# A change to a kernel

A Trainium2 kernel in Tile for eight cores. Each change is traced through the code before it is run; then its result is given, and at the end why.

## The inputs

From the reference program:

~~~python
D_MODEL = 1024
BATCH = 1
SEQ = 512
DEPTH = 1
HEAD_DIM = 64
MOBA_HEADS = D_MODEL // (2 * HEAD_DIM)
DIFF_HEADS = D_MODEL // (4 * HEAD_DIM)
MOBA_WIDTH = MOBA_HEADS * HEAD_DIM
DIFF_QK_WIDTH = DIFF_HEADS * 2 * HEAD_DIM
DIFF_V_DIM = 2 * HEAD_DIM
DIFF_WIDTH = DIFF_HEADS * DIFF_V_DIM
MIX_WIDTH = MOBA_WIDTH + DIFF_WIDTH
IN_PROJ_WIDTH = 3 * MOBA_WIDTH + 2 * DIFF_QK_WIDTH + DIFF_WIDTH
MOBA_BLOCK = 256
MOBA_TOPK = 3
MOBA_QCHUNK = 32
DENSE_QBLOCK = 128
FFN_HIDDEN = ((8 * D_MODEL + 3 * 256 - 1) // (3 * 256)) * 256
ROPE_THETA = 10000.0
RMS_EPS = 1e-6
kernel_name = "hymba_moba_diffattn_swiglu"
_drawn_inputs = setup_float32
def setup_float32(seed: int = 0) -> dict:
    key = jax.random.key(0)
    ks = jax.random.split(key, 17)
    f32 = jnp.float32
    def nrm(k, shape, scale):
        return jax.random.normal(k, shape, f32) * scale
    def gain(k, shape):
        return 1.0 + 0.02 * jax.random.normal(k, shape, f32)
    L = DEPTH
    return {
        "x": jax.random.normal(ks[0], (BATCH, SEQ, D_MODEL), f32),
        "attn_norm": gain(ks[1], (L, D_MODEL)),
        "w_in": nrm(ks[2], (L, D_MODEL, IN_PROJ_WIDTH), D_MODEL ** -0.5),
        "moba_q_norm": gain(ks[3], (L, HEAD_DIM)),
        "moba_k_norm": gain(ks[4], (L, HEAD_DIM)),
        "diff_q_norm": gain(ks[5], (L, HEAD_DIM)),
        "diff_k_norm": gain(ks[6], (L, HEAD_DIM)),
        "lambda_q1": nrm(ks[7], (L, HEAD_DIM), 0.1),
        "lambda_k1": nrm(ks[8], (L, HEAD_DIM), 0.1),
        "lambda_q2": nrm(ks[9], (L, HEAD_DIM), 0.1),
        "lambda_k2": nrm(ks[10], (L, HEAD_DIM), 0.1),
        "diff_subln": gain(ks[11], (L, DIFF_V_DIM)),
        "w_out": nrm(ks[12], (L, MIX_WIDTH, D_MODEL), MIX_WIDTH ** -0.5),
        "ffn_norm": gain(ks[13], (L, D_MODEL)),
        "w_gate": nrm(ks[14], (L, D_MODEL, FFN_HIDDEN), D_MODEL ** -0.5),
        "w_up": nrm(ks[15], (L, D_MODEL, FFN_HIDDEN), D_MODEL ** -0.5),
        "w_down": nrm(ks[16], (L, FFN_HIDDEN, D_MODEL), FFN_HIDDEN ** -0.5),
    }
def setup_float32(seed=0):
    import zlib
    import numpy as np
    out = dict(_drawn_inputs(seed))
    spreads = {}
    factors = {'attn_norm': 2.757,
     'moba_q_norm': 8.0,
     'moba_k_norm': 8.0,
     'diff_q_norm': 4.857,
     'diff_k_norm': 4.754,
     'lambda_k1': 2.926,
     'lambda_q2': 7.528,
     'lambda_k2': 8.0,
     'diff_subln': 4.741,
     'ffn_norm': 4.152}
    for name, (base, spread) in spreads.items():
        noise = np.random.default_rng([zlib.crc32(name.encode()), seed]).standard_normal(out[name].shape)
        drawn = base * np.exp(spread * noise) if base else spread * noise
        out[name] = __import__('jax').numpy.asarray(drawn.astype(out[name].dtype))
    for name, factor in factors.items():
        out[name] = (out[name] * factor).astype(out[name].dtype)
    return out
def setup_inputs():
    return {k: jnp.asarray(v).astype(jnp.bfloat16) for k, v in setup_float32(0).items()}
~~~

## The kernel

This version passes the check below.

~~~python
import math
import ml_dtypes
import numpy as np
import concourse.bass as bass
from concourse import mybir
from concourse.kernels.custom_comms.operand import get_peer_info
from concourse.libnrt import ArmIdentity
BF = mybir.dt.bfloat16
F16 = mybir.dt.float16
F32 = mybir.dt.float32
ACT = mybir.ActivationFunctionType
ALU = mybir.AluOpType
AX = mybir.AxisListType
P = 128
EPS = 1e-6
GROUPS = [list(range(8))]
HALF = 1408
CHUNKS = [(0, 512), (512, 512), (1024, 384)]
ORDER = """
xp30:pe xp10:pe ssq0:act vaT:pe xp20:pe ga:dve xp00:pe xp21:pe xp11:pe xp31:pe xe02:dve ssqs:act xe01:act xp01:pe
xsT:pe xe00:act vqT:pe mse0:dve xe03:dve vsT:pe ssq1:act gs:dve projq0:pe gb:dve epsd0:pool projk0:pe cpq0:act xsE:dve
mse1:dve rot0q0:dve a2ax:pool epsd1:pool gotx:net sqq0:act sqk0:act pe1q0:pe pe1k0:pe lnq0:act rot1q0:dve cpk0:act
lnk0:act exq0:act ssqr:dve rot0k0:dve pe2q0:pe projk1:pe rot1k0:dve mse2:dve sqk1:act rs1:pool exk0:act mse3:dve
cpk1:act lam0:pool epsd2:pool epsd3:pool projq1:pe rs3:pool lam1:dve out1q0:dve cpq1:act pe2k0:pe pe1k1:pe sqq1:act
out0q0:dve rot1k1:dve rot0q1:dve outk0:dve v0:pe pe1q1:pe rot1q1:dve lam2:act S00:pe rot0k1:dve S10:pe rs0:pool
lnk1:act S11:pe M10:dve pe2k1:pe S01:pe exk1:act M11:dve outk1:dve lnq1:act pe2q1:pe ve0:act v1:pe exq1:act rs2:pool
M00:dve out1q1:dve E11:act out0q1:dve E00:act E10:act S12:pe lam3:pool S13:pe T11:pe M01:dve M12:dve S03:pe M13:dve
ve1:act M03:dve R11:dve E01:act E12:act v2:pe ve2:dve E13:act C11:dve T12:pe E03:act v3:pe T13:pe ve3:act T10:pe
R12:dve V11:pe C12:dve V12:pe C10:act R10:dve R03:dve C13:dve O11:dve S02:pe R13:dve V10:pe O12:act lam4:pool V13:pe
T00:pe D11:pool vbT:pe O10:act D12:pool M02:dve T01:pe T03:pe D10:dve R01:dve O13:act D13:dve E02:act T02:pe a2a1:pool
C01:dve C03:dve gf:dve C00:act V03:pe V00:pe R00:dve V01:pe C02:dve R02:dve O01:dve O03:dve zx0:pe D01:dve V02:pe
O00:act got1:net D03:pool D00:dve O02:act D02:dve cb1:dve a2a0:pool cb0:dve dsq2:dve dsq3:act got0:net zx1:pe dsq0:dve
dsq1:act warm:pe dmn:dve drs:act dn1:act dn3:dve dn0:dve mT:pe warm2:pe dn2:act dT:pe mE:dve opm1:pe opm0:pe dE:dve
opd0:pe silu:act hE0:dve opd1:pe g0a:pe sq20:act x2E0:dve sq21:act ss2:pe hE2:dve g0b:pe ssl:dve x2E1:dve swap:pool
"""
def input_shard_spec():
    return {
        "w_out": (None, None, "hbm"),
        "w_gate": (None, None, "hbm"),
        "w_up": (None, None, "hbm"),
        "w_down": (None, "hbm", None),
    }
def _tables():
    pos = np.arange(512, dtype=np.float64)
    inv = 1.0 / (10000.0 ** (np.arange(0, 64, 2) / 64.0))
    ang = inv[:, None] * pos[None, :]
    cos = np.tile(np.cos(ang), (4, 1))
    sin = np.tile(np.sin(ang), (4, 1))
    t16 = np.concatenate([cos[:, :256], sin[:, :256], cos[:, 256:], sin[:, 256:]], axis=1).astype(np.float16)
    perm = np.zeros((P, P))
    for b in range(2):
        for i in range(32):
            perm[b * 64 + 32 + i, b * 64 + i] = -1.0
            perm[b * 64 + i, b * 64 + 32 + i] = 1.0
    ones = np.ones((P, P))
    blk = np.zeros((P, P))
    blk[:64, :64] = 1.0 / 64
    blk[64:, 64:] = 1.0 / 64
    i = np.arange(P)
    mq = np.where(i[None, :] > i[:, None], -1e30, 0.0)
    tb = np.concatenate([ones, blk, perm, mq], axis=1).astype(ml_dtypes.bfloat16)
    sel = np.zeros((2, 2, P, P))
    for h in range(2):
        sel[h, h] = np.eye(P)
    sel = sel.transpose(2, 0, 1, 3).reshape(P, 4 * P).astype(ml_dtypes.bfloat16)
    return t16, tb, np.eye(P).astype(ml_dtypes.bfloat16), sel
class _Plan:
    def __init__(self):
        self.ops = {}
        self.then = {}
        self.insts = {}
    def add(self, name, eng, deps, fn, alloc=None, uses=()):
        self.ops[name] = dict(eng=eng if isinstance(eng, dict) else {eng[0]: eng[1]}, deps=list(deps), fn=fn,
                              alloc=alloc, uses=([alloc] if alloc else []) + list(uses))
    def arrive(self, name, t):
        self.ops[name] = dict(at=t, deps=[])
    def run(self, order):
        for item in order.split():
            name, eng = item.split(":")
            self.insts[name] = self.ops[name]["fn"](eng)
            for issue in self.then.get(name, ()):
                issue()
def _after(tc, inst, *deps):
    for d in deps:
        tc.add_manual_dep(
            inst.ins, d.ins.name,
            mybir.DependencyInfo(mybir.DependencyClass.Sync, mybir.DependencyReason.DATA), reason="order of loads")
def kernel(tc, ins, outs):
    nc = tc.nc
    with tc.manual_schedule():
        _body(tc, nc, ins, outs)
def _body(tc, nc, ins, outs):
    x = ins["x"][0]
    out = outs[0][0]
    t16_np, tb_np, id_np, sel_np = _tables()
    t16_d = nc.inline_tensor(t16_np, name="t16")
    tb_d = nc.inline_tensor(tb_np, name="tb")
    id_d = nc.inline_tensor(id_np, name="idt")
    sel_d = nc.inline_tensor(sel_np, name="sel")
    with (
        tc.sbuf_pool(name="wts", bufs=1) as wp,
        tc.sbuf_pool(name="acts", bufs=1) as ap_,
        tc.sbuf_pool(name="work", bufs=3) as wk,
        tc.psum_pool(name="ps", bufs=8) as pp,
    ):
        def bank(name, dt=F32):
            return pp.tile([P, 2048 // (4 if dt == F32 else 2)], dt, name=name, tag="bank")
        idt = wp.tile([P, P], BF, name="idt")
        ident = idt[:]
        xt = [ap_.tile([P, 1024], BF, name=f"x{t}") for t in range(2)]
        xs = ap_.tile([P, 256], BF, name="xs")
        nc.scalar.dma_start(out=idt[:], in_=id_d[:, :])
        nc.scalar.dma_start(out=xt[1][:], in_=x[P:2 * P, :])
        nc.scalar.preload_act_table_set("natural_log_exp_and_others")
        nc.sync.dma_start(out=xt[0][:], in_=x[0:P, :])
        va = wp.tile([8, P], BF, name="va")
        nc.gpsimd.dma_start(out=va[:], in_=ins["attn_norm"][0].rearrange("(k p) -> k p", p=P))
        dummy = wp.tile([P, 512], BF, name="dummy")
        nc.vector.memset(dummy[:], 0.0)
        pid = nc.sync.partition_id()
        off64 = nc.sync.snap(pid * 64)
        srow = nc.sync.snap((pid // 4) * 128 + 256)
        scol = nc.sync.snap((pid % 4) * 256)
        vs = wp.tile([2, P], BF, name="vs")
        apid = nc.scalar.partition_id()
        acol = nc.scalar.snap((apid % 4) * 256)
        nc.scalar.dma_start(out=vs[:], in_=ins["attn_norm"][0][bass.ds(acol, 256)].rearrange("(k p) -> k p", p=P))
        nc.sync.dma_start(out=xs[:], in_=x[bass.ds(srow, P), bass.ds(scol, 256)])
        w3 = ins["w_in"][0].rearrange("(k p) e -> p k e", p=P)
        wraw = wp.tile([P, 8, 448], BF, name="wraw")
        def load_w(dst, seg):
            return nc.sync.dma_start(out=wraw[:, :, dst:dst + 64], in_=w3[:, :, seg * 512:(seg + 1) * 512][:, :, bass.ds(off64, 64)])
        t16 = wp.tile([P, 2, 2, 256], F16, name="t16")
        tb = wp.tile([P, 4, P], BF, name="tb")
        for dst, seg in ((0, 0), (64, 3), (128, 1), (192, 4)):
            load_w(dst, seg)
        vq = wp.tile([2, P], BF, name="vq")
        nc.gpsimd.dma_start(out=vq[0:1, 0:64], in_=ins["moba_q_norm"][0:1, :])
        nc.gpsimd.dma_start(out=vq[0:1, 64:128], in_=ins["diff_q_norm"][0:1, :])
        nc.gpsimd.dma_start(out=vq[1:2, 0:64], in_=ins["moba_k_norm"][0:1, :])
        nc.gpsimd.dma_start(out=vq[1:2, 64:128], in_=ins["diff_k_norm"][0:1, :])
        nc.sync.dma_start(out=t16[:, 0], in_=t16_d[:, 0:512].rearrange("p (a b) -> p a b", a=2))
        nc.sync.dma_start(out=tb[:].rearrange("p a b -> p (a b)"), in_=tb_d[:, :])
        ones, blk, perm, mq = (tb[:, i, :] for i in range(4))
        vb = wp.tile([5, P], BF, name="vb")
        lv = wp.tile([P, 4, 64], BF, name="lv")
        nc.sync.dma_start(out=vb[4:5, :], in_=ins["diff_subln"][0:1, :])
        for i, nm in enumerate(("lambda_q1", "lambda_k1", "lambda_q2", "lambda_k2")):
            nc.sync.dma_start(out=lv[:, i, :], in_=ins[nm][0:1, :].broadcast_to([P, 64]))
        xr = ap_.tile([P, 512], BF, name="xr")
        sel = wp.tile([P, 2, P], BF, name="sel")
        wo = wp.tile([P, 8, 512], BF, name="wo")
        wo_d = ins["w_out"][0].rearrange("(k p) e -> p k e", p=P)
        wg = wp.tile([P, 8, HALF], BF, name="wg")
        wu = wp.tile([P, 8, HALF], BF, name="wu")
        wd = wp.tile([P, 11, 1024], BF, name="wd")
        wd_d = ins["w_down"][0].rearrange("(k p) e -> p k e", p=P)
        off128 = nc.sync.snap((pid // 2) * 128)
        mine = nc.sync.snap((pid % 2) * 512)
        other = nc.sync.snap(512 - (pid % 2) * 512)
        selo = nc.sync.snap((pid % 2) * 256)
        def late_loads(first):
            ld = load_w(256, 2)
            _after(tc, ld, *first)
            nc.sync.dma_start(out=wraw[:, :, 320:448], in_=w3[:, :, 2560:3072][:, :, bass.ds(off128, 128)])
            nc.sync.dma_start(out=t16[:, 1], in_=t16_d[:, 512:1024].rearrange("p (a b) -> p a b", a=2))
            nc.sync.dma_start(out=vb[0:4, :], in_=ins["ffn_norm"][0][bass.ds(mine, 512)].rearrange("(k p) -> k p", p=P))
            nc.sync.dma_start(out=xr[:], in_=x[bass.ds(off128, P), bass.ds(mine, 512)])
            nc.sync.dma_start(out=sel[:].rearrange("p a b -> p (a b)"), in_=sel_d[:, bass.ds(selo, 256)])
            for k in (4, 0):
                nc.sync.dma_start(out=wo[:, k:k + 4, :], in_=wo_d[:, k:k + 4, :])
            gu_load(0, 0, 0)
            gu_load(0, 0, 1)
            gu_load(1, 0, 0)
        def gu_load(c, half, i):
            lo, n = CHUNKS[c]
            src = ins[("w_gate", "w_up")[i]][0][bass.ds(other if half else mine, 512), lo:lo + n]
            return nc.sync.dma_start(out=(wg, wu)[i][:, 4 * half:4 * half + 4, lo:lo + n], in_=src.rearrange("(k p) e -> p k e", p=P))
        def wd_load(k0, k1, lo, n):
            return nc.sync.dma_start(out=wd[:, k0:k1, lo:lo + n], in_=wd_d[:, k0:k1, lo:lo + n])
        vt = ap_.tile([P, 4, 192], BF, name="vt")
        qz = [ap_.tile([P, 512], F16, name=f"qz{m}") for m in range(2)]
        nc.vector.memset(qz[0][64:128, :], 0.0)
        nc.vector.memset(qz[1][0:64, :], 0.0)
        mh = wp.tile([P, 4], F32, name="mh")
        nc.vector.memset(mh[:], -0.5)
        pw = bank("pw")
        for i in range(5):
            nc.tensor.matmul(pw[:], lhsT=dummy[:, 0:P], rhs=dummy[:], start=True, stop=True)
        PIECES = [(0, 256), (256, 256), (512, 256), (768, 128), (896, 128)]
        DIRECT = 5
        ya = [wo[:, :, 0:256], wo[:, :, 256:512], wraw[:, :, 0:256]]
        ya += [wraw[:, :, 256:384], ap_.tile([P, 8, 128], BF, name="ya4")[:]]
        STORES = [(0, 1), (1, 2), (2, 3), (3, 5)]
        rx = ap_.tile([P, 8, 256], F16, name="rx")
        rq8 = ap_.tile([P, 8, 1], F32, name="rq8")
        rom = ap_.tile([P, 8, 64], BF, name="rom")
        rod = ap_.tile([P, 8, 128], BF, name="rod")
        hTr = ap_.tile([P, 4, P], BF, name="hTr")
        ssr = ap_.tile([P, 1], F32, name="ssr")
        arms = [ArmIdentity(k, n=128) for k in range(128)]
        place = {a.logical: a.pa for a in arms}
        opened = tc.collective(replica_groups=GROUPS, shared_outs=[rx[:], rq8[:], rom[:], rod[:], hTr[:], ssr[:]], sems=5)
        cc = opened.__enter__()
        plan = _Plan()
        add = plan.add
        B = {}
        for nm, t in (("x0", 2.85), ("x1", 3.8), ("xs", 4.0), ("vs", 4.9), ("wq", 5.4), ("wk", 6.9), ("t16a", 7.3), ("tb", 7.7), ("fifo", 6.7),
                      ("wv", 10.9), ("t16b", 11.4), ("va", 3.1), ("vq", 4.8), ("vb", 11.4), ("lv", 8.2), ("xr", 12.5)):
            plan.arrive(nm, t)
        def E(e):
            return nc.vector if e == "dve" else nc.gpsimd
        def scaled(e, dst, src, s):
            if e == "act":
                return nc.scalar.activation(dst, src, ACT.Copy, scale=s)
            return nc.vector.tensor_scalar(out=dst, in0=src, scalar1=s, scalar2=None, op0=ALU.mult)
        def take(name, dt=F32):
            B[name] = bank(name.split(".")[0], dt)
            return B[name]
        ga = wp.tile([P, 8], F32, name="ga")
        add("vaT", ("pe", 0.05), ["va"], lambda e: nc.tensor.transpose(take("pv", BF)[:, 0:8], va[:], ident[0:8, 0:8]), alloc="pv")
        add("ga", ("dve", 0.07), ["vaT"], lambda e: nc.vector.tensor_scalar(
            out=ga[:], in0=B["pv"][:, 0:8], scalar1=1.0 / 16, scalar2=None, op0=ALU.mult), uses=["pv"])
        gb = wp.tile([P, 2], F32, name="gb")
        def f_gb(e):
            nc.vector.tensor_scalar(out=gb[:, 0:1], in0=B["pgb"][:, 0:1], scalar1=0.125, scalar2=None, op0=ALU.mult)
            nc.vector.tensor_copy(gb[:, 1:2], B["pgb"][:, 1:2])
        add("vqT", ("pe", 0.05), ["vq"], lambda e: nc.tensor.transpose(take("pgb", BF)[:, 0:2], vq[:], ident[0:2, 0:2]), alloc="pgb")
        add("gb", ("dve", 0.14), ["vqT"], f_gb, uses=["pgb"])
        gf = wp.tile([P, 5], F32, name="gf")
        def f_gf(e):
            nc.vector.tensor_copy(gf[:, 0:4], B["pgf"][:, 0:4])
            nc.vector.tensor_scalar(out=gf[:, 4:5], in0=B["pgf"][:, 4:5], scalar1=0.8, scalar2=None, op0=ALU.mult)
        add("vbT", ("pe", 0.05), ["vb"], lambda e: nc.tensor.transpose(take("pgf", BF)[:, 0:5], vb[:], ident[0:5, 0:5]), alloc="pgf")
        add("gf", ("dve", 0.14), ["vbT"], f_gf, uses=["pgf"])
        gsub = gf[:, 4:5]
        xT = ap_.tile([P, 8, 256], F16, name="xT")
        xsend = ap_.tile([P, 256], F16, name="xsend")
        qsend = ap_.tile([P, 1], F32, name="qsend")
        ss = ap_.tile([P, 4], F32, name="ss")
        mse = ap_.tile([P, 4], F32, name="mse")
        rs = ap_.tile([P, 4], F32, name="rs")
        epsd = ap_.tile([P, 4, P], BF, name="epsd")
        def f_ssq(t):
            def f(e):
                sq = wk.tile([P, 1024], BF, name="sqx")
                if e == "act":
                    nc.scalar.activation(sq[:], xt[t][:], ACT.Square, accum_out=ss[:, t:t + 1])
                else:
                    nc.vector.scalar_tensor_tensor(out=sq[:], in0=xt[t][:], scalar=1.0, in1=xt[t][:], op0=ALU.mult, op1=ALU.mult, accum_out=ss[:, t:t + 1])
            return f
        def f_xp(h, j, t):
            def f(e):
                if t == 0:
                    take(f"pt.{h}{j}", BF)
                for i in range(2):
                    k = 2 * j + i
                    nc.tensor.transpose(
                        B[f"pt.{h}{j}"][:, i * 512 + t * P:i * 512 + (t + 1) * P], xt[2 * h + t][:, k * P:(k + 1) * P], ident)
            return f
        def f_xe(h, j):
            def f(e):
                for i in range(2):
                    k = 2 * j + i
                    scaled(e, xT[:, k, :], B[f"pt.{h}{j}"][:, i * 512:i * 512 + 256], ga[:, k:k + 1])
            return f
        def f_mse(t):
            return lambda e: nc.vector.tensor_scalar(
                out=mse[:, t:t + 1], in0=ss[:, t:t + 1], scalar1=1.0 / (1024 * 256), scalar2=EPS / 256, op0=ALU.mult, op1=ALU.add)
        def f_epsd(t):
            return lambda e: E(e).tensor_scalar(out=epsd[:, t, :], in0=ident, scalar1=mse[:, t:t + 1], scalar2=EPS, op0=ALU.mult, op1=ALU.mult)
        def f_rs(t):
            return lambda e: nc.gpsimd.tensor_tensor(out=rs[:, t:t + 1], in0=mse[:, t:t + 1], in1=mh[:, 0:1], op=ALU.pow)
        for t in range(2):
            add(f"ssq{t}", {"act": 1.04, "dve": 1.14}, [f"x{t}"], f_ssq(t))
        for t in range(4):
            add(f"mse{t}", ("dve", 0.07), [f"ssq{t}" if t < 2 else "ssqr"], f_mse(t))
            add(f"epsd{t}", ("pool", 0.34), [f"mse{t}"], f_epsd(t))
            add(f"rs{t}", ("pool", 0.5), [f"mse{t}"], f_rs(t))
        for j in range(4):
            b = f"pt.0{j}"
            add(f"xp{j}0", ("pe", 0.2), ["x0"], f_xp(0, j, 0), alloc=b)
            add(f"xp{j}1", ("pe", 0.2), ["x1", f"xp{j}0"], f_xp(0, j, 1), uses=[b])
            add(f"xe0{j}", {"dve": 0.52, "act": 0.72}, [f"xp{j}1", "ga"], f_xe(0, j), uses=[b])
        gs = wp.tile([P, 2], F32, name="gs")
        send = []
        def f_xsT(e):
            pt = take("ptx", BF)
            for i in range(2):
                nc.tensor.transpose(pt[:, i * P:(i + 1) * P], xs[:, i * P:(i + 1) * P], ident)
        def f_xsE(e):
            for i in range(2):
                send.append(scaled(e, xsend[:, i * P:(i + 1) * P], B["ptx"][:, i * P:(i + 1) * P], gs[:, i:i + 1]))
        def f_ssqs(e):
            sq = wk.tile([P, 256], BF, name="sqs", bufs=1)
            acc = qsend[:]
            if e == "act":
                i = nc.scalar.activation(sq[:], xs[:], ACT.Square, accum_out=acc)
            else:
                i = nc.vector.scalar_tensor_tensor(out=sq[:], in0=xs[:], scalar=1.0, in1=xs[:], op0=ALU.mult, op1=ALU.mult, accum_out=acc)
            send.append(i)
        def f_a2ax(e):
            inc = cc.remote_dma_broadcast_einops(rx[:], xsend[:], remote_sem=cc.sems[0], repeat="R p f -> S p R f")
            inc += cc.remote_dma_broadcast_einops(rq8[:], qsend[:], remote_sem=cc.sems[0], repeat="R p f -> S p R f")
            cc.wait_inc(cc.sems[0], inc, acquire=[rx[:], rq8[:]])
            late_loads(send)
        add("vsT", ("pe", 0.05), ["vs"], lambda e: nc.tensor.transpose(take("pvs", BF)[:, 0:2], vs[:], ident[0:2, 0:2]), alloc="pvs")
        add("gs", ("dve", 0.07), ["vsT"], lambda e: nc.vector.tensor_scalar(
            out=gs[:], in0=B["pvs"][:, 0:2], scalar1=1.0 / 16, scalar2=None, op0=ALU.mult), uses=["pvs"])
        add("xsT", ("pe", 0.2), ["xs"], f_xsT, alloc="ptx")
        add("xsE", {"dve": 0.4, "act": 0.5}, ["xsT", "gs"], f_xsE, uses=["ptx"])
        add("ssqs", {"dve": 0.34, "act": 0.4}, ["xs"], f_ssqs)
        add("a2ax", ("pool", 0.5), ["xsE", "ssqs"], f_a2ax)
        add("gotx", ("net", 2.35), ["a2ax", "fifo"], lambda e: None)
        add("ssqr", ("dve", 0.08), ["gotx"], lambda e: nc.vector.tensor_reduce(
            out=ss[:, 2:4], in_=rq8[:].rearrange("p (t j) o -> p t (j o)", t=2), axis=AX.X, op=ALU.add))
        XDEP = [[f"xe0{j}" for j in range(4)], ["gotx"]]
        def x_moving(h, k):
            if h == 0:
                return xT[:, k, :]
            return rx[:, k // 2:8:4, (k % 2) * P:(k % 2 + 1) * P]
        def x_rows(t, k):
            if t < 2:
                return xT[:, k, t * P:(t + 1) * P]
            return rx[:, 4 * (t - 2) + k // 2, (k % 2) * P:(k % 2 + 1) * P]
        kT = ap_.tile([P, 512], F16, name="kT")
        T = {}
        def f_proj(n, h):
            lo = {"q": 0, "k": 128}[n]
            def f(e):
                pq = take(f"pq.{n}{h}")
                for k in range(8):
                    nc.tensor.matmul(pq[:, 0:256] if h == 0 else pq[:, 0:256].rearrange("p (a b) -> p a b", a=2), lhsT=wraw[:, k, lo:lo + P], rhs=x_moving(h, k), start=(k == 0), stop=(k == 7))
            return f
        def f_cp(n, h):
            def f(e):
                T["g", n, h] = wk.tile([P, 256], F16, name="qg", bufs=4)
                g = gb[:, 0:1] if n == "q" else gb[:, 1:2]
                nc.scalar.activation(T["g", n, h][:], B[f"pq.{n}{h}"][:, 0:256], ACT.Copy, scale=g)
            return f
        def f_sq(n, h):
            def f(e):
                T["s", n, h] = wk.tile([P, 256], BF, name="sqq", bufs=4)
                nc.scalar.activation(T["s", n, h][:], B[f"pq.{n}{h}"][:, 0:256], ACT.Square)
            return f
        def f_rot(n, h, i):
            def f(e):
                T[i, n, h] = wk.tile([P, 256], F16, name=f"rot{i}", bufs=4)
                E(e).tensor_tensor(out=T[i, n, h][:], in0=T["g", n, h][:], in1=t16[:, h, i, :], op=ALU.mult)
            return f
        def f_pe1(n, h):
            def f(e):
                pm = take(f"pm.{n}{h}")
                nc.tensor.matmul(pm[:, 0:256], lhsT=ones, rhs=epsd[:, 2 * h:2 * h + 2, :].rearrange("p a b -> p (a b)"), start=True, stop=False)
                nc.tensor.matmul(pm[:, 0:256], lhsT=blk, rhs=T["s", n, h][:], start=False, stop=True)
            return f
        def f_pe2(n, h):
            def f(e):
                pr = take(f"pr.{n}{h}")
                nc.tensor.matmul(pr[:, 0:256], lhsT=ident, rhs=T[0, n, h][:], start=True, stop=False)
                nc.tensor.matmul(pr[:, 0:256], lhsT=perm, rhs=T[1, n, h][:], start=False, stop=True)
            return f
        def f_ln(n, h):
            def f(e):
                T["r", n, h] = wk.tile([P, 256], F32, name="rq", bufs=4)
                nc.scalar.activation(T["r", n, h][:], B[f"pm.{n}{h}"][:, 0:256], ACT.Ln)
            return f
        def f_ex(n, h):
            return lambda e: nc.scalar.activation(T["r", n, h][:], T["r", n, h][:], ACT.Exp, scale=-0.5)
        def f_out(n, h, p0, m, d):
            return lambda e: nc.vector.tensor_tensor(
                out=d[p0:p0 + m, h * 256:(h + 1) * 256], in0=B[f"pr.{n}{h}"][p0:p0 + m, 0:256], in1=T["r", n, h][p0:p0 + m, :], op=ALU.mult)
        for h in range(2):
            for n in "qk":
                b, c, d = f"pq.{n}{h}", f"pm.{n}{h}", f"pr.{n}{h}"
                add(f"proj{n}{h}", ("pe", 0.95 if h == 0 else 1.06), ["w" + n] + XDEP[h], f_proj(n, h), alloc=b)
                add(f"cp{n}{h}", ("act", 0.36), [f"proj{n}{h}", "gb"], f_cp(n, h), uses=[b])
                add(f"sq{n}{h}", ("act", 0.26), [f"proj{n}{h}"], f_sq(n, h), uses=[b])
                for i in range(2):
                    add(f"rot{i}{n}{h}", {"dve": 0.2, "pool": 0.63}, [f"cp{n}{h}", "t16a" if h == 0 else "t16b"], f_rot(n, h, i))
                add(f"pe1{n}{h}", ("pe", 0.27), [f"sq{n}{h}", f"epsd{2 * h}", f"epsd{2 * h + 1}", "tb"], f_pe1(n, h), alloc=c)
                add(f"pe2{n}{h}", ("pe", 0.27), [f"rot0{n}{h}", f"rot1{n}{h}", "tb"], f_pe2(n, h), alloc=d)
                add(f"ln{n}{h}", ("act", 0.26), [f"pe1{n}{h}"], f_ln(n, h), uses=[c])
                add(f"ex{n}{h}", ("act", 0.31), [f"ln{n}{h}"], f_ex(n, h))
                if n == "q":
                    add(f"out1q{h}", ("dve", 0.33), [f"ex{n}{h}", f"pe2{n}{h}"], f_out(n, h, 64, 64, qz[1]), uses=[d])
                    add(f"out0q{h}", ("dve", 0.33), [f"ex{n}{h}", f"pe2{n}{h}"], f_out(n, h, 0, 64, qz[0]), uses=[d])
                else:
                    add(f"outk{h}", ("dve", 0.33), [f"ex{n}{h}", f"pe2{n}{h}"], f_out(n, h, 0, P, kT), uses=[d])
        def f_v(t):
            def f(e):
                pv_ = take(f"pvv.{t}")
                for k in range(8):
                    nc.tensor.matmul(pv_[:, 0:192], lhsT=x_rows(t, k), rhs=wraw[:, k, 256:448], start=(k == 0), stop=(k == 7))
            return f
        def f_ve(t):
            def f(e):
                scaled(e, vt[:, t, :], B[f"pvv.{t}"][:, 0:192], rs[:, t:t + 1])
            return f
        for t in range(4):
            add(f"v{t}", ("pe", 0.8), ["wv"] + XDEP[t // 2], f_v(t), alloc=f"pvv.{t}")
            add(f"ve{t}", {"act": 0.3, "dve": 0.33}, [f"v{t}", f"rs{t}"], f_ve(t), uses=[f"pvv.{t}"])
        so = [ap_.tile([P, 8, 64], BF, name="som"), ap_.tile([P, 8, 128], BF, name="sod")]
        ro = [rom, rod]
        VT, DV = [vt[:, :, 0:64], vt[:, :, 64:192]], [64, 128]
        def f_S(m, t):
            def f(e):
                w = (t + 1) * P
                s = take(f"s.{m}{t}")
                nc.tensor.matmul(s[:, 0:w], lhsT=qz[m][:, t * P:w], rhs=kT[:, 0:w], start=True, stop=False)
                nc.tensor.matmul(s[:, t * P:w], lhsT=ident, rhs=mq, start=False, stop=True)
            return f
        def f_M(m, t):
            def f(e):
                w = (t + 1) * P
                T["nm", m, t] = wk.tile([P, 1], F32, name="nm", bufs=8)
                nc.vector.tensor_reduce(out=T["nm", m, t][:], in_=B[f"s.{m}{t}"][:, 0:w], axis=AX.X, op=ALU.max, negate=True)
            return f
        def f_E(m, t):
            def f(e):
                w = (t + 1) * P
                T["sm", m, t] = wk.tile([P, 1], F32, name="sm", bufs=8)
                T["p", m, t] = wk.tile([P, 512], BF, name="pb", bufs=8)
                return nc.scalar.activation(T["p", m, t][:, 0:w], B[f"s.{m}{t}"][:, 0:w], ACT.Exp, bias=T["nm", m, t][:], accum_out=T["sm", m, t][:])
            return f
        def f_T(m, t):
            def f(e):
                pt = take(f"ptp.{m}{t}", BF)
                for k in range(t + 1):
                    nc.tensor.transpose(pt[:, k * P:(k + 1) * P], T["p", m, t][:, k * P:(k + 1) * P], ident)
            return f
        def f_C(m, t):
            def f(e):
                w = (t + 1) * P
                T["pT", m, t] = wk.tile([P, 512], BF, name="pT", bufs=8)
                src = B[f"ptp.{m}{t}"][:, 0:w]
                if e == "act":
                    nc.scalar.copy(T["pT", m, t][:, 0:w], src)
                else:
                    nc.vector.tensor_copy(T["pT", m, t][:, 0:w], src)
            return f
        def f_R(m, t):
            def f(e):
                T["rc", m, t] = wk.tile([P, 1], F32, name="rc", bufs=8)
                nc.vector.reciprocal(T["rc", m, t][:], T["sm", m, t][:])
            return f
        def f_V(m, t):
            def f(e):
                po = take(f"po.{m}{t}")
                for k in range(t + 1):
                    nc.tensor.matmul(po[:, 0:DV[m]], lhsT=T["pT", m, t][:, k * P:(k + 1) * P], rhs=VT[m][:, k, :], start=(k == 0), stop=(k == t))
            return f
        def f_O(m, t):
            def f(e):
                return scaled(e, so[m][:, 2 * t, :], B[f"po.{m}{t}"][:, 0:DV[m]], T["rc", m, t][:])
            return f
        def f_D(m, t):
            def f(e):
                dst, src = so[m][:, 2 * t + 1, :], so[m][:, 2 * t, :]
                return nc.scalar.copy(dst, src) if e == "act" else E(e).tensor_copy(dst, src)
            return f
        for m in (1, 0):
            for t in range(4):
                w = (t + 1) * P
                n = f"{m}{t}"
                hs = range(t // 2 + 1)
                add("S" + n, ("pe", 0.066 + w / 1950), [f"out{m}q{t // 2}"] + [f"outk{h}" for h in hs], f_S(m, t), alloc="s." + n)
                add("M" + n, ("dve", 0.07 + w / 960), ["S" + n], f_M(m, t), uses=["s." + n])
                add("E" + n, ("act", 0.24 + w / 1200), ["M" + n], f_E(m, t), uses=["s." + n])
                add("T" + n, ("pe", 0.066 * (t + 1)), ["E" + n], f_T(m, t), alloc="ptp." + n)
                add("C" + n, {"dve": 0.07 + w / 1920, "act": 0.15 + w / 1200}, ["T" + n], f_C(m, t), uses=["ptp." + n])
                add("V" + n, ("pe", 0.066 * (t + 1)), ["C" + n] + [f"ve{k}" for k in range(t + 1)], f_V(m, t), alloc="po." + n)
                add("R" + n, ("dve", 0.08), ["E" + n], f_R(m, t))
                add("O" + n, {"act": 0.25 if m else 0.2, "dve": 0.26 if m else 0.2}, ["V" + n, "R" + n], f_O(m, t), uses=["po." + n])
                add("D" + n, {"pool": 0.3, "dve": 0.12, "act": 0.2}, ["O" + n], f_D(m, t))
        def paced(at, gates, *loads):
            def issue():
                for i, load in enumerate(loads):
                    ld = load()
                    if not i:
                        _after(tc, ld, *[plan.insts[g] for g in gates])
            plan.then.setdefault(at, []).append(issue)
        def gul(*a):
            return lambda: gu_load(*a)
        paced("a2a1", [f"{w}1{t}" for t in range(4) for w in "OD"], gul(1, 0, 1))
        paced("a2a0", [f"{w}0{t}" for t in range(4) for w in "OD"], gul(0, 1, 0), gul(0, 1, 1), gul(1, 1, 0), gul(1, 1, 1))
        paced("swap", ["ssl"], gul(2, 0, 0), gul(2, 0, 1), gul(2, 1, 0), gul(2, 1, 1),
              lambda: wd_load(0, 6, 0, 512), lambda: wd_load(6, 11, 0, 512), lambda: wd_load(0, 11, 512, 256),
              lambda: wd_load(0, 11, 768, 256))
        def a2a(m):
            inc = cc.remote_dma_broadcast_einops(ro[m][:], so[m][:], remote_sem=cc.sems[1 + m], rearrange="R p S f -> S p R f")
            cc.wait_inc(cc.sems[1 + m], inc, acquire=[ro[m][:]])
        for m in (1, 0):
            add(f"a2a{m}", ("pool", 0.5), [f"{w}{m}{t}" for t in range(4) for w in "OD"] + (["gotx"] if m else ["got1"]), lambda e, m=m: a2a(m))
            add(f"got{m}", ("net", 1.7 if m else 1.35), [f"a2a{m}"], lambda e: None)
        lp = ap_.tile([P, 2, 64], F32, name="lp")
        ls = ap_.tile([P, 2], F32, name="ls")
        le = ap_.tile([P, 2], F32, name="le")
        nlam = ap_.tile([P, 1], F32, name="nlam")
        lam0 = 0.8 - 0.6 * math.exp(0.0)
        add("lam0", ("pool", 0.4), ["lv"], lambda e: nc.gpsimd.tensor_tensor(out=lp[:], in0=lv[:, 0:4:2, :], in1=lv[:, 1:4:2, :], op=ALU.mult))
        add("lam1", ("dve", 0.2), ["lam0"], lambda e: nc.vector.tensor_reduce(out=ls[:], in_=lp[:], axis=AX.X, op=ALU.add))
        add("lam2", ("act", 0.1), ["lam1"], lambda e: nc.scalar.activation(le[:], ls[:], ACT.Exp))
        add("lam3", ("pool", 0.2), ["lam2"], lambda e: nc.gpsimd.tensor_tensor(out=nlam[:], in0=le[:, 1:2], in1=le[:, 0:1], op=ALU.subtract))
        add("lam4", ("pool", 0.2), ["lam3"], lambda e: nc.gpsimd.tensor_scalar(out=nlam[:], in0=nlam[:], scalar1=-lam0, scalar2=None, op0=ALU.add))
        mT = ap_.tile([P, 8, P], BF, name="mT")
        cb = ap_.tile([P, 4, P], F32, name="cb")
        dss = ap_.tile([P, 4], F32, name="dss")
        drs = ap_.tile([P, 4], F32, name="drs")
        dn = ap_.tile([P, 4, P], BF, name="dn")
        def f_cb(i):
            return lambda e: nc.vector.scalar_tensor_tensor(
                out=cb[:, 2 * i:2 * i + 2, :], in0=rod[:, 4 * i + 1:4 * i + 4:2, :], scalar=nlam[:], in1=rod[:, 4 * i:4 * i + 4:2, :],
                op0=ALU.mult, op1=ALU.add)
        for i in range(2):
            add(f"cb{i}", ("dve", 0.4), ["got1", "lam4"], f_cb(i))
        def f_dsq(j):
            def f(e):
                jk = wk.tile([P, P], F32, name="jk", bufs=4)
                if e == "act":
                    nc.scalar.activation(jk[:], cb[:, j, :], ACT.Square, accum_out=dss[:, j:j + 1])
                else:
                    nc.vector.scalar_tensor_tensor(out=jk[:], in0=cb[:, j, :], scalar=1.0, in1=cb[:, j, :], op0=ALU.mult, op1=ALU.mult, accum_out=dss[:, j:j + 1])
            return f
        def f_drs(e):
            nc.scalar.activation(drs[:], drs[:], ACT.Ln)
            nc.scalar.activation(drs[:], drs[:], ACT.Exp, scale=-0.5)
        def f_dT(e):
            pt = take("ptd", BF)
            for j in range(4):
                nc.tensor.transpose(pt[:, j * P:(j + 1) * P], dn[:, j, :], ident)
        def f_mT(e):
            pt = take("ptm", BF)
            for i in range(4):
                nc.tensor.transpose(pt[:, i * P:(i + 1) * P], rom[:, 2 * i:2 * i + 2, :].rearrange("p a b -> p (a b)"), ident)
        def f_mE(e):
            src = B["ptm"][:, 0:512].rearrange("p (a b) -> p a b", a=4)
            if e == "act":
                nc.scalar.copy(mT[:, 0:4, :], src)
            else:
                nc.vector.tensor_copy(mT[:, 0:4, :], src)
        for j in range(4):
            add(f"dsq{j}", {"dve": 0.2, "act": 0.3}, [f"cb{j // 2}"], f_dsq(j))
            add(f"dn{j}", {"dve": 0.2, "act": 0.26}, ["drs"], lambda e, j=j: scaled(e, dn[:, j, :], cb[:, j, :], drs[:, j:j + 1]))
        add("dmn", ("dve", 0.07), [f"dsq{j}" for j in range(4)], lambda e: nc.vector.tensor_scalar(
            out=drs[:], in0=dss[:], scalar1=1.0 / 128, scalar2=EPS, op0=ALU.mult, op1=ALU.add))
        add("drs", ("act", 0.34), ["dmn"], f_drs)
        add("silu", ("act", 1.28), ["drs"], lambda e: nc.scalar.preload_act_table_set("silu_and_others"))
        add("warm2", ("pe", 0.53), ["mT"], lambda e: [f_warm(e) for i in range(2)], uses=["pw2"])
        add("dT", ("pe", 0.26), ["warm2"] + [f"dn{j}" for j in range(4)], f_dT, alloc="ptd")
        add("dE", {"dve": 0.4, "act": 0.58}, ["dT", "gf"], lambda e: scaled(
            e, mT[:, 4:8, :], B["ptd"][:, 0:512].rearrange("p (a b) -> p a b", a=4), gsub), uses=["ptd"])
        add("mT", ("pe", 0.26), ["got0", "warm"], f_mT, alloc="ptm")
        add("mE", {"dve": 0.33, "act": 0.58}, ["mT"], f_mE, uses=["ptm"])
        def f_warm(e):
            nc.tensor.matmul(B["pw2"][:], lhsT=dummy[:, 0:P], rhs=dummy[:], start=True, stop=True)
        def f_warm0(e):
            take("pw2")
            for i in range(3):
                f_warm(e)
        add("warm", ("pe", 0.8), ["a2a0"], f_warm0, alloc="pw2")
        started = {}
        def f_zx(n):
            def f(e):
                po = take(f"po{n}")
                nc.tensor.matmul(po[:, 0:256], lhsT=dummy[:, 0:P], rhs=dummy[:, 0:256], start=True, stop=False)
                for i in range(2):
                    fb = 2 * n + i
                    nc.tensor.matmul(po[:, i * P:(i + 1) * P], lhsT=xr[:, fb * P:(fb + 1) * P], rhs=ident, start=False, stop=False)
            return f
        def f_op(n, lo):
            def f(e):
                started[n] = started.get(n, 0) + 1
                for i in range(2):
                    fb = 2 * n + i
                    for k in range(lo, lo + 4):
                        nc.tensor.matmul(B[f"po{n}"][:, i * P:(i + 1) * P], lhsT=wo[:, k, fb * P:(fb + 1) * P], rhs=mT[:, k, :],
                                         start=False, stop=started[n] == 2 and i == 1 and k == lo + 3)
            return f
        for n in range(2):
            add(f"zx{n}", ("pe", 0.27), ["xr"], f_zx(n), alloc=f"po{n}")
            add(f"opm{n}", ("pe", 0.53), ["mE", f"zx{n}"], f_op(n, 0), uses=[f"po{n}"])
            add(f"opd{n}", ("pe", 0.53), ["dE", f"zx{n}"], f_op(n, 4), uses=[f"po{n}"])
        hT = ap_.tile([P, 4, P], BF, name="hT")
        x2T = ap_.tile([P, 4, P], BF, name="x2T")
        sq2 = ap_.tile([P, 4, P], BF, name="sq2")
        ssl = ap_.tile([P, 1], F32, name="ssl")
        r2 = ap_.tile([P, 1], F32, name="r2")
        def f_hE(k0):
            def f(e):
                src = B[f"po{k0 // 2}"][:, 0:256]
                if e == "dve":
                    return nc.vector.tensor_tensor(
                        out=hT[:, k0:k0 + 2, :], in0=src.rearrange("p (a b) -> p a b", a=2),
                        in1=gf[:, k0:k0 + 2].unsqueeze(2).broadcast_to([P, 2, P]), op=ALU.mult)
                for i in range(2):
                    inst = nc.scalar.activation(hT[:, k0 + i, :], src[:, i * P:(i + 1) * P], ACT.Copy, scale=gf[:, k0 + i:k0 + i + 1])
                return inst
            return f
        def f_x2E(n):
            def f(e):
                src = B[f"po{n}"][:, 0:256].rearrange("p (a b) -> p a b", a=2)
                if e == "act":
                    nc.scalar.copy(x2T[:, 2 * n:2 * n + 2, :], src)
                else:
                    nc.vector.tensor_copy(x2T[:, 2 * n:2 * n + 2, :], src)
            return f
        def f_sq2(n):
            return lambda e: nc.scalar.activation(
                sq2[:, 2 * n:2 * n + 2, :], B[f"po{n}"][:, 0:256].rearrange("p (a b) -> p a b", a=2), ACT.Square)
        def f_ss2(e):
            pss = take("pss")
            for k in range(4):
                nc.tensor.matmul(pss[:, 0:1], lhsT=sq2[:, k, :], rhs=ones[:, 0:1], start=(k == 0), stop=(k == 3))
        def f_swap(e):
            for arm in tc.SwitchCoreId(engines=[mybir.EngineType.Pool], n=128):
                to = get_peer_info(arm.pa, place[arm.logical ^ 1])
                back = get_peer_info(place[arm.logical ^ 1], arm.pa)
                for sem, dst, src in ((cc.sems[3], hTr, hT), (cc.sems[4], ssr, ssl)):
                    cc.remote_dma(dst[:], src[:], remote_sem=sem, pid=to.peer_pid, routing_id=to.peer_routing_id, dma_engine_mask=to.peer_dma_mask)
                    cc.wait_inc(sem, back.peer_dma_mask.bit_count(), acquire=[dst[:]])
        def f_g0(lo):
            def f(e):
                for i in range(2):
                    if lo == 0:
                        take(f"gu{i}")
                    for k in range(lo, lo + 2):
                        nc.tensor.matmul(B[f"gu{i}"][:], lhsT=hT[:, k, :], rhs=(wg, wu)[i][:, k, 0:512], start=(k == 0), stop=False)
            return f
        for n in range(2):
            k0 = 2 * n
            add(f"hE{k0}", {"dve": 0.34, "act": 0.5}, [f"opm{n}", f"opd{n}", "gf"], f_hE(k0), uses=[f"po{n}"])
            add(f"sq2{n}", ("act", 0.3), [f"opm{n}", f"opd{n}"], f_sq2(n), uses=[f"po{n}"])
            add(f"x2E{n}", {"dve": 0.34, "act": 0.3}, [f"opm{n}", f"opd{n}"], f_x2E(n), uses=[f"po{n}"])
        add("ss2", ("pe", 0.1), ["sq20", "sq21"], f_ss2, alloc="pss")
        add("ssl", ("dve", 0.07), ["ss2"], lambda e: nc.vector.tensor_copy(ssl[:], B["pss"][:, 0:1]), uses=["pss"])
        add("swap", ("pool", 0.5), ["ssl", "hE0", "hE2"], f_swap)
        add("g0a", ("pe", 1.05), ["hE0"], f_g0(0), alloc="gu0", uses=["gu1"])
        add("g0b", ("pe", 1.05), ["hE2", "g0a"], f_g0(2), uses=["gu0", "gu1"])
        plan.run(ORDER)
        opened.__exit__(None, None, None)
        opened = tc.collective(replica_groups=GROUPS, shared_outs=[wo[:], wraw[:]] + ya[4:], sems=len(PIECES) + DIRECT)
        cc = opened.__enter__()
        nc.vector.tensor_tensor(out=r2[:], in0=ssl[:], in1=ssr[:], op=ALU.add)
        nc.vector.tensor_scalar(out=r2[:], in0=r2[:], scalar1=1.0 / 1024, scalar2=EPS, op0=ALU.mult, op1=ALU.add)
        nc.gpsimd.tensor_tensor(out=r2[:], in0=r2[:], in1=mh[:, 0:1], op=ALU.pow)
        aT = ap_.tile([P, 11, P], BF, name="aT")
        gu = {(0, 0): B["gu0"], (0, 1): B["gu1"]}
        def gate_up(c, half):
            lo, n = CHUNKS[c]
            for i in range(2):
                if (c, i) not in gu:
                    gu[c, i] = bank("pgu")
                for k in range(4):
                    nc.tensor.matmul(gu[c, i][:, 0:n], lhsT=(hT, hTr)[half][:, k, :], rhs=(wg, wu)[i][:, 4 * half + k, lo:lo + n],
                                     start=half == 0 and k == 0, stop=half == 1 and k == 3)
        aas = {}
        def act(c):
            lo, n = CHUNKS[c]
            sg = wk.tile([P, 512], BF, name="sg")
            nc.scalar.activation(sg[:, 0:n], gu[c, 0][:, 0:n], ACT.Silu, scale=r2[:])
            aas[c] = wk.tile([P, 512], BF, name="aa")
            nc.vector.scalar_tensor_tensor(out=aas[c][:, 0:n], in0=gu[c, 1][:, 0:n], scalar=r2[:], in1=sg[:, 0:n], op0=ALU.mult, op1=ALU.mult)
        def actT(c):
            lo, n = CHUNKS[c]
            pt = bank("pta", BF)
            for i in range(n // P):
                nc.tensor.transpose(pt[:, i * P:(i + 1) * P], aas[c][:, i * P:(i + 1) * P], ident)
            nc.vector.tensor_copy(aT[:, lo // P:(lo + n) // P, :], pt[:, 0:n].rearrange("p (a b) -> p a b", b=P))
        gate_up(1, 0)
        gate_up(0, 1)
        act(0)
        gate_up(1, 1)
        actT(0)
        act(1)
        gate_up(2, 0)
        actT(1)
        gate_up(2, 1)
        act(2)
        y = ap_.tile([P, 1024], BF, name="y")
        pd = {}
        def down(i, fs):
            lo, n = PIECES[i]
            if i not in pd:
                pd[i] = bank("pd")
            for f in fs:
                nc.tensor.matmul(pd[i][:, 0:n], lhsT=aT[:, f, :], rhs=wd[:, f, lo:lo + n], start=(f == 0), stop=False)
        def y_piece(i):
            lo, n = PIECES[i]
            for k in range(lo // P, (lo + n) // P):
                nc.tensor.matmul(pd[i][:, k * P - lo:(k + 1) * P - lo], lhsT=x2T[:, k % 4, :], rhs=sel[:, k // 4, :], start=False, stop=(k + 1) * P == lo + n)
            if i == 0:
                nc.vector.tensor_copy(y[:, lo:lo + n], pd[i][:, 0:n])
            else:
                nc.scalar.copy(y[:, lo:lo + n], pd[i][:, 0:n])
        down(0, range(0, 7))
        actT(2)
        down(0, range(7, 11))
        y_piece(0)
        for i in range(1, len(PIECES)):
            down(i, range(11))
            y_piece(i)
        done = cc.sems[len(PIECES):]
        yo = [ap_.tile([P, 4, sum(n for lo, n in PIECES[i0:i1])], BF, name=f"yo{i0}") for i0, i1 in STORES]
        for arm in tc.SwitchCoreId(engines=[mybir.EngineType.Pool, mybir.EngineType.DVE, mybir.EngineType.SP], n=128):
            rank = arm.logical % 8
            root = place[arm.logical - rank]
            if rank:
                to = get_peer_info(arm.pa, root)
                for i, (lo, n) in enumerate(PIECES):
                    cc.remote_dma(ya[i][:, rank, :], y[:, lo:lo + n], remote_sem=cc.sems[i], local_sem=done[i],
                                  pid=to.peer_pid, routing_id=to.peer_routing_id, dma_engine_mask=to.peer_dma_mask)
                for i, (lo, n) in enumerate(PIECES):
                    cc.wait_inc(done[i], to.peer_dma_mask.bit_count(), acquire_for_writing=[y[:, lo:lo + n]], block_collective=True)
                continue
            total = sum(get_peer_info(place[arm.logical + r], root).peer_dma_mask.bit_count() for r in range(1, 8))
            cc.wait_entry_barrier(synchronizes=[wo[:], wraw[:]] + ya[4:])
            for i in range(len(PIECES)):
                cc.wait_inc(cc.sems[i], total, acquire=[ya[i]])
            for j, (i0, i1) in enumerate(STORES):
                lo0, hi0 = PIECES[i0][0], sum(PIECES[i1 - 1])
                for i in range(i0, i1):
                    lo, n = PIECES[i]
                    sl = slice(lo - lo0, lo - lo0 + n)
                    nc.vector.tensor_tensor(out=yo[j][:, 1:4, sl], in0=ya[i][:, 2:8:2, :], in1=ya[i][:, 3:8:2, :], op=ALU.add)
                    nc.gpsimd.tensor_tensor(out=yo[j][:, 0, sl], in0=y[:, lo:lo + n], in1=ya[i][:, 1, :], op=ALU.add)
                nc.sync.dma_start(out=out[:, lo0:hi0].rearrange("(a p) f -> p a f", p=P), in_=yo[j][:])
        opened.__exit__(None, None, None)
~~~

## The check

Each version is built for the chip and then run in the instruction-level simulator with its race detector on. The run must end, and the outputs must be finite and agree with the reference within bounds. A version can fail by a data race, a semaphore race, a deadlock, NaN or inf, wrong values, a read of memory that it has not written, or a refusal by the build. The simulator fills memory that was never written with NaN and refuses most reads of bytes that still belong to an earlier tile. Tile gives a tile its slot at its first write; tiles of one tag take their slots in the order in which the code first writes them, while other ready work may be reordered; a deadlock over slots is found when the kernel is built.

## Change 1, to the kernel above

~~~diff
--- before.py
+++ after.py
@@ -188,7 +188,7 @@
         for i in range(5):
             nc.tensor.matmul(pw[:], lhsT=dummy[:, 0:P], rhs=dummy[:], start=True, stop=True)
         PIECES = [(0, 256), (256, 256), (512, 256), (768, 128), (896, 128)]
-        DIRECT = 5
+        DIRECT = 4
         ya = [wo[:, :, 0:256], wo[:, :, 256:512], wraw[:, :, 0:256]]
         ya += [wraw[:, :, 256:384], ap_.tile([P, 8, 128], BF, name="ya4")[:]]
         STORES = [(0, 1), (1, 2), (2, 3), (3, 5)]
@@ -707,22 +707,25 @@
             root = place[arm.logical - rank]
             if rank:
                 to = get_peer_info(arm.pa, root)
-                for i, (lo, n) in enumerate(PIECES):
+                for i, (lo, n) in enumerate(PIECES[:DIRECT]):
                     cc.remote_dma(ya[i][:, rank, :], y[:, lo:lo + n], remote_sem=cc.sems[i], local_sem=done[i],
                                   pid=to.peer_pid, routing_id=to.peer_routing_id, dma_engine_mask=to.peer_dma_mask)
-                for i, (lo, n) in enumerate(PIECES):
+                cc.remote_dma_broadcast_einops(ya[4], y[:, 896:1024], remote_sem=cc.sems[4], repeat="R p f -> S p R f")
+                cc.wait_inc(cc.sems[4], 14, acquire=[ya[4]])
+                for i, (lo, n) in enumerate(PIECES[:DIRECT]):
                     cc.wait_inc(done[i], to.peer_dma_mask.bit_count(), acquire_for_writing=[y[:, lo:lo + n]], block_collective=True)
                 continue
             total = sum(get_peer_info(place[arm.logical + r], root).peer_dma_mask.bit_count() for r in range(1, 8))
             cc.wait_entry_barrier(synchronizes=[wo[:], wraw[:]] + ya[4:])
-            for i in range(len(PIECES)):
+            for i in range(DIRECT):
                 cc.wait_inc(cc.sems[i], total, acquire=[ya[i]])
+            cc.wait_inc(cc.sems[4], 14, acquire=[ya[4]])
             for j, (i0, i1) in enumerate(STORES):
                 lo0, hi0 = PIECES[i0][0], sum(PIECES[i1 - 1])
                 for i in range(i0, i1):
                     lo, n = PIECES[i]
                     sl = slice(lo - lo0, lo - lo0 + n)
                     nc.vector.tensor_tensor(out=yo[j][:, 1:4, sl], in0=ya[i][:, 2:8:2, :], in1=ya[i][:, 3:8:2, :], op=ALU.add)
-                    nc.gpsimd.tensor_tensor(out=yo[j][:, 0, sl], in0=y[:, lo:lo + n], in1=ya[i][:, 1, :], op=ALU.add)
+                    (nc.vector if i == 4 else nc.gpsimd).tensor_tensor(out=yo[j][:, 0, sl], in0=y[:, lo:lo + n], in1=ya[i][:, 1, :], op=ALU.add)
                 nc.sync.dma_start(out=out[:, lo0:hi0].rearrange("(a p) f -> p a f", p=P), in_=yo[j][:])
         opened.__exit__(None, None, None)
~~~

### Trace

1. The diff by hunk.
 - Hunk 1: `DIRECT` goes from 5 to 4. The second collective's `sems=len(PIECES) + DIRECT` becomes 9, and `done = cc.sems[len(PIECES):]` has 4 entries.
 - Hunk 2, sender arm: direct sends and `done` waits cover pieces 0 to 3. Piece 4, `y[:, 896:1024]`, leaves by `remote_dma_broadcast_einops` into `ya[4]` on `cc.sems[4]`, followed by a wait for 14.
 - Hunk 2, root arm: the `total` waits cover 0 to 3, and piece 4 waits for the literal 14.
 - Hunk 2, sum: the row-0 add of piece 4 moves from `nc.gpsimd` to `nc.vector`.

2. Semaphore indices. There are 9, numbered 0 to 8. `remote_sem=cc.sems[i]` uses 0 to 3, the broadcast uses 4, and `done[0..3]` is 5 to 8. The first trip pairs 0 with 5, the last pairs 3 with 8. No index is used twice, and `done[4]` is no longer named. `PIECES[:DIRECT]` is (0,256), (256,256), (512,256), (768,128), so `ya[0..3]` receive the same widths as before.

3. Shapes and bytes of piece 4. `PIECES[4]` is (896, 128), so `y[:, 896:1024]` is [128, 128] BF and `ya[4]` is the tile `ya4`, [128, 8, 128] BF. In `a2ax` the same string `"R p f -> S p R f"` takes `xsend` [128, 256] to `rx` [128, 8, 256]. Here [128, 128] goes to [128, 8, 128], with the sender's rank in the middle index. The direct send wrote `ya[4][:, rank, :]`, so rank 1 still lands in row 1 and rank 7 in row 7. The root reads rows 2:8:2, 3:8:2 and 1. Row 0 is written by nobody, as the root sends nothing; is row 0 read? The slices 2,4,6 / 3,5,7 / 1 omit it, and the root's own term comes from `y[:, lo:lo + n]`.

4. Count on the root. Seven cores run the `if rank:` arm, and rank 0 skips it. A wait for 14 is met exactly if each sender gives 2 increments at each receiver. The call returns `inc`, used elsewhere as the count for all eight senders, but its value is not printed. The Trainium skill says that a DMA runs on up to 16 SDMA engines, each posting +1. Sixteen engines divided over eight receivers would give 2 per receiver, hence 16 from eight senders and 14 from seven. That fits the literal, but the library lines that fix it are left out. A share above 2 would let the wait pass early; one below 2 would hang it.

5. Count on a non-root core. Rank 3 receives from ranks 1 to 7, its own copy included if the broadcast reaches the sender. Does it? `x_moving` for `h == 1` reads `rx[:, k // 2:8:4, ...]`: k=0 reads rows 0 and 4, k=7 reads rows 3 and 7, so all eight rows of `rx` are read on every core, and only the broadcast writes `rx`. The self copy is therefore part of it. Rank 3 receives seven shares, the same as the root, and the same 14 serves both.

6. Does a non-root wait block its own send, making a cycle? In the arm the four direct sends and the broadcast are written before `cc.wait_inc(cc.sems[4], 14, ...)`. Each core sends before it waits. The root sends nothing and waits only. No core's send depends on another core's piece 4, so the order of the code contains no cycle.

7. Writes arriving early. Non-root cores become receivers of `ya[4]`, which they were not before. `ya4` is a tile of its own in the `bufs=1` pool `acts`, is listed through `ya[4:]` in `shared_outs`, and has no other writer or reader in the kernel. An early arrival on a non-root core would overwrite no live bytes. On the root, `cc.wait_entry_barrier(synchronizes=[wo[:], wraw[:]] + ya[4:])` still stands. `wo` and `wraw`, whose old contents matter, are targeted only by the unchanged direct sends.

8. Source lifetime. The `done[4]` wait with `acquire_for_writing=[y[:, lo:lo + n]]` is gone for columns 896 to 1023. Does anything rewrite `y` after the broadcast? `y_piece(4)` is the last writer of these columns and comes before the switch; nothing after the arm writes `y`. The removed wait also had `block_collective=True`, holding the sender until its copy had been sent. Now every receiver waits for 14 on the copies it gets, root and non-root alike, so no destination finishes the collective with a copy still to arrive. The three earlier broadcasts likewise pass no `local_sem`, and their sources `xsend`, `qsend` and `so` are not rewritten.

9. Readiness of the source. `y[:, 896:1024]` is written by `nc.scalar.copy` in `y_piece(4)`, and the broadcast names that slice as its input. The scheduler tracks the tile access, as it does for `so[m]` in `a2a`. The ScalarE engine is outside the switch's list, but the direct send of piece 4 before the change read the same bytes under the same arrangement.

10. The moved add. The instruction is `nc.vector.tensor_tensor` with `yo[3][:, 0, 128:256]` out, `y[:, 896:1024]` and `ya[4][:, 1, :]` in. With `STORES[3] = (3, 5)`, `lo0` is 768, so `sl` is 128 to 256 for i=4. All operands are BF in SBUF and start at partition 0, so the Trainium skill's two-input quadrant hazard is absent. Its neighbour on VectorE writes rows 1 to 3 of the same slice, disjoint from row 0. DVE is in the switch's engine list. The store of `yo[3]` still depends on Pool for i=3 and on DVE for both.

11. Broadcast inside an arm. All earlier broadcasts stand outside a switch and are run by all eight cores; this one stands in 112 of 128 arms. `cc.remote_dma` and `wait_inc` inside arms are already used in `f_swap`. Whether the broadcast's lowering may stand in an arm, with the root absent, is not printed. Pool issues it, and Pool is in the engine list. This remains open and cannot be counted as a fault from the lines shown.

12. Weighing. Indices, rows, lifetimes and the moved add close. The riskiest new access is the root's read of `ya[4]` behind the literal 14. It is closed by `cc.wait_inc(cc.sems[4], 14, acquire=[ya[4]])` with seven senders at two increments each. Two things rest on unprinted library lines: the share of 2, and the broadcast standing in an arm. A wait that passes early, a hang or a build refusal would follow if either fails. No printed line shows a failure, so a pass is forecast, with only moderate confidence.

Verdict before the run: it passes the check (chance of passing: 54 in 100).

### Result

The version passed the check.

## Why change 1 passed

A near version failed with a semaphore race:

~~~text
concourse.bass_interp.WorkerRaceCondition: Worker process crashed during simulation: 3 (exit code 1), 4 (exit code 1), 5 (exit code 1)
Worker 3 raised bass_rust.SemaphoreRace: SP (I-7004) waits for semaphore $101 collective_0_88 >= 46, which counts Pool (I-3362) (incremented it to 48), but core 2 (I-1463), which incremented it to 34, is not ordered after it: on hardware it may land before the wait and be what the wait sees instead.
(The other workers' errors are in this exception's `raised`, and on stderr.)
~~~

From that version to this one:

~~~diff
--- before.py
+++ after.py
@@ -712,4 +712,5 @@
                                   pid=to.peer_pid, routing_id=to.peer_routing_id, dma_engine_mask=to.peer_dma_mask)
                 cc.remote_dma_broadcast_einops(ya[4], y[:, 896:1024], remote_sem=cc.sems[4], repeat="R p f -> S p R f")
+                cc.wait_inc(cc.sems[4], 14, acquire=[ya[4]])
                 for i, (lo, n) in enumerate(PIECES[:DIRECT]):
                     cc.wait_inc(done[i], to.peer_dma_mask.bit_count(), acquire_for_writing=[y[:, lo:lo + n]], block_collective=True)
~~~

The riskiest place is the non-root arm. `repeat=` is a push, so each of seven senders adds 2 to `cc.sems[4]` on every core: 14 on the root and 14 on each sender, its own copy included.

The rule, from the tools' settled behaviour, is that arms may announce different totals on one slot, and the join pads the smaller ones up to the largest. In the near version only the root arm announces, by `cc.wait_inc(cc.sems[4], 14, acquire=[ya[4]])`, against nothing in the sender arm. On a non-root core the join therefore pads 14 while the pushed 14 also arrive unannounced.

The message fits on worker 3. Core 2 brings $101 to 34, and Pool brings it to 48, which is 34 + 14. The SP wait is for 46, which is 32 + 14. The base of 32 is inferred from these values, and the message does not say that Pool's increment is the pad (likely). Core 2's push is ordered neither after the wait nor after the increments that the wait counts, so pad and pushes can both meet it.

The line `cc.wait_inc(cc.sems[4], 14, acquire=[ya[4]])` in the sender arm announces the same 14 as the root. No pad is needed, and the count that is waited for is exactly the seven pushes. The original direct sends incremented only the root's `cc.sems[i]`, so there a pad met no arrivals.

On a chip. No chip run of this version is shown, and a pass in the simulator leaves that open.

The trace in hindsight. The forecast was right. Steps 4 and 5 decided it: seven shares of 2 arrive on every core, so 14 suits both arms. The padding at the join was not seen, so the danger of leaving out the announcement went unnamed.

Step 6 is false: "Each core sends before it waits". The declared wait executes nothing by default and holds no engine.

Step 8 is false in the same way: "Now every receiver waits for 14". On a non-root core nothing reads `ya[4]`, so no instruction of the collective waits for its count; the announced 14 is waited for at the end of the kernel. Its "three earlier broadcasts" counts the printed calls: two in `a2ax` and one in `a2a`, which runs for each of two values of `m`, so four broadcasts are issued.

The share of 2 in step 4 was a guess from sixteen engines; the tools' rule gives it. The result settles step 11's doubt: the broadcast may stand in an arm.

To carry over. When a direct send to one core becomes a broadcast push inside one arm of a switch, count the increments that now land on every core and check that each arm announces that count on the slot, even where the data is never read.
